# Splitting the GpSimd low-part subtraction of the weight chunks into pieces, and rewriting the engine-order planner with named turns, new instruction costs and a model of the shared VectorE/GpSimd port

A Trainium2 kernel in Tile, reviewed for correctness before it was run.

## The reference

~~~python
import math
import jax, jax.numpy as jnp
from jax import lax
import numpy as np
D_MODEL = 1024
BATCH = 1
SEQ = 512
DEPTH = 1
HEAD_DIM = 64
MIX_WIDTH = D_MODEL
N_GROUPS = 4
GROUP_WIDTH = MIX_WIDTH // N_GROUPS
HEADS_PER_GROUP = GROUP_WIDTH // HEAD_DIM
FOX_HEADS = HEADS_PER_GROUP
MOBA_HEADS = HEADS_PER_GROUP
SB_HEADS = HEADS_PER_GROUP
SWA_HEADS = HEADS_PER_GROUP
SWA_KV_HEADS = SWA_HEADS // 2
SWA_KV_WIDTH = SWA_KV_HEADS * HEAD_DIM
QUERY_BLOCK = 128
MOBA_BLOCK = 256
MOBA_TOPK = 3
MOBA_QUERY_CHUNK = 32
SWA_WINDOW = 128
NUM_BUCKETS = 32
REL_MAX_DISTANCE = 1024
RMS_EPS = 1e-6
FORGET_BIAS_INIT = 2.0
NEG_INF = -1e30
ATTN_SCALE = HEAD_DIM ** -0.5
SPLIT_SIZES = (
    GROUP_WIDTH, GROUP_WIDTH, GROUP_WIDTH, FOX_HEADS, GROUP_WIDTH,
    GROUP_WIDTH, GROUP_WIDTH, GROUP_WIDTH, GROUP_WIDTH,
    GROUP_WIDTH, GROUP_WIDTH, GROUP_WIDTH, GROUP_WIDTH,
    GROUP_WIDTH, SWA_KV_WIDTH, SWA_KV_WIDTH, GROUP_WIDTH,
)
IN_WIDTH = sum(SPLIT_SIZES)
kernel_name = 'hybrid_fox_moba_stickbreak_swa_block'
def rms_norm(x, gain):
    xf = x.astype(jnp.float32)
    y = xf * lax.rsqrt(jnp.mean(xf * xf, axis=-1, keepdims=True) + RMS_EPS)
    return (y * gain.astype(jnp.float32)).astype(x.dtype)
def split_columns(proj):
    parts, off = [], 0
    for w in SPLIT_SIZES:
        parts.append(proj[..., off:off + w])
        off += w
    return parts
def to_heads(t, n):
    b, s, _ = t.shape
    return t.reshape(b, s, n, HEAD_DIM).transpose(0, 2, 1, 3)
def from_heads(o):
    b, h, s, d = o.shape
    return o.transpose(0, 2, 1, 3).reshape(b, s, h * d)
def unblock(out):
    nb, b, h, qb, d = out.shape
    return out.transpose(1, 2, 0, 3, 4).reshape(b, h, nb * qb, d)
def rel_bucket(dist):
    max_exact = NUM_BUCKETS // 2
    d = jnp.maximum(dist, 0)
    log_ratio = jnp.log(jnp.maximum(d, 1).astype(jnp.float32) / max_exact) / math.log(REL_MAX_DISTANCE / max_exact)
    large = max_exact + (log_ratio * (NUM_BUCKETS - max_exact)).astype(jnp.int32)
    large = jnp.minimum(large, NUM_BUCKETS - 1)
    return jnp.where(d < max_exact, d, large)
def forgetting_attention(q, k, v, log_f):
    b, h, t_len, d = q.shape
    c = jnp.cumsum(log_f, axis=-1)
    pos = jnp.arange(t_len)
    def block(i):
        start = i * QUERY_BLOCK
        q_i = lax.dynamic_slice_in_dim(q, start, QUERY_BLOCK, axis=2)
        c_i = lax.dynamic_slice_in_dim(c, start, QUERY_BLOCK, axis=2)
        t = start + jnp.arange(QUERY_BLOCK)
        s = jnp.einsum('bhqd,bhkd->bhqk', q_i, k).astype(jnp.float32) * ATTN_SCALE
        s = s + c_i[..., :, None] - c[..., None, :]
        s = jnp.where(t[:, None] >= pos[None, :], s, NEG_INF)
        p = jax.nn.softmax(s, axis=-1).astype(v.dtype)
        return jnp.einsum('bhqk,bhkd->bhqd', p, v)
    return unblock(lax.map(block, jnp.arange(t_len // QUERY_BLOCK)))
def moba_attention(q, k, v, rel_bias_h):
    b, h, t_len, d = q.shape
    t_pad = -(-t_len // MOBA_BLOCK) * MOBA_BLOCK
    if t_pad != t_len:
        padw = ((0, 0), (0, 0), (0, t_pad - t_len), (0, 0))
        q, k, v = jnp.pad(q, padw), jnp.pad(k, padw), jnp.pad(v, padw)
    nblk = t_pad // MOBA_BLOCK
    k_eff = min(MOBA_TOPK, nblk)
    k_blocks = k.reshape(b, h, nblk, MOBA_BLOCK, d)
    v_blocks = v.reshape(b, h, nblk, MOBA_BLOCK, d)
    k_mean = jnp.mean(k_blocks.astype(jnp.float32), axis=3)
    gate = jnp.einsum('bhtd,bhnd->bhtn', q.astype(jnp.float32), k_mean)
    q_blk = jnp.arange(t_pad) // MOBA_BLOCK
    past = jnp.arange(nblk)[None, :] < q_blk[:, None]
    gate = jnp.where(past, gate, NEG_INF)
    _, sel = lax.top_k(gate, k_eff)
    n_valid = jnp.minimum(q_blk, k_eff)
    sel_valid = jnp.arange(k_eff)[None, :] < n_valid[:, None]
    b_idx = jnp.arange(b)[:, None, None, None]
    h_idx = jnp.arange(h)[None, :, None, None]
    h_idx5 = h_idx[..., None]
    blk_off = jnp.arange(MOBA_BLOCK)
    def chunk(ci):
        start = ci * MOBA_QUERY_CHUNK
        q_c = lax.dynamic_slice_in_dim(q, start, MOBA_QUERY_CHUNK, axis=2)
        sel_c = lax.dynamic_slice_in_dim(sel, start, MOBA_QUERY_CHUNK, axis=2)
        valid_c = lax.dynamic_slice_in_dim(sel_valid, start, MOBA_QUERY_CHUNK, axis=0)
        t = start + jnp.arange(MOBA_QUERY_CHUNK)
        k_sel = k_blocks[b_idx, h_idx, sel_c]
        v_sel = v_blocks[b_idx, h_idx, sel_c]
        s_sel = jnp.einsum('bhqd,bhqnkd->bhqnk', q_c, k_sel).astype(jnp.float32) * ATTN_SCALE
        key_pos = sel_c[..., None] * MOBA_BLOCK + blk_off
        dist = t[None, None, :, None, None] - key_pos
        s_sel = s_sel + rel_bias_h[h_idx5, rel_bucket(dist)].astype(jnp.float32)
        s_sel = jnp.where(valid_c[None, None, :, :, None], s_sel, NEG_INF)
        own_start = (start // MOBA_BLOCK) * MOBA_BLOCK
        k_own = lax.dynamic_slice_in_dim(k, own_start, MOBA_BLOCK, axis=2)
        v_own = lax.dynamic_slice_in_dim(v, own_start, MOBA_BLOCK, axis=2)
        s_own = jnp.einsum('bhqd,bhkd->bhqk', q_c, k_own).astype(jnp.float32) * ATTN_SCALE
        dist_own = t[:, None] - (own_start + blk_off)[None, :]
        s_own = s_own + rel_bias_h[:, rel_bucket(dist_own)][None].astype(jnp.float32)
        s_own = jnp.where(dist_own >= 0, s_own, NEG_INF)
        n_sel = k_eff * MOBA_BLOCK
        s_all = jnp.concatenate([s_sel.reshape(b, h, MOBA_QUERY_CHUNK, n_sel), s_own], axis=-1)
        p = jax.nn.softmax(s_all, axis=-1).astype(v.dtype)
        p_sel = p[..., :n_sel].reshape(b, h, MOBA_QUERY_CHUNK, k_eff, MOBA_BLOCK)
        p_own = p[..., n_sel:]
        return (jnp.einsum('bhqnk,bhqnkd->bhqd', p_sel, v_sel)
                + jnp.einsum('bhqk,bhkd->bhqd', p_own, v_own))
    out = unblock(lax.map(chunk, jnp.arange(t_pad // MOBA_QUERY_CHUNK)))
    return out[:, :, :t_len]
def stick_breaking_attention(q, k, v):
    b, h, t_len, d = q.shape
    pos = jnp.arange(t_len)
    def block(i):
        start = i * QUERY_BLOCK
        q_i = lax.dynamic_slice_in_dim(q, start, QUERY_BLOCK, axis=2)
        t = start + jnp.arange(QUERY_BLOCK)
        z = jnp.einsum('bhqd,bhkd->bhqk', q_i, k).astype(jnp.float32) * ATTN_SCALE
        strict = pos[None, :] < t[:, None]
        log_keep = jnp.where(strict, jax.nn.log_sigmoid(-z), 0.0)
        suffix = lax.cumsum(log_keep, axis=3, reverse=True) - log_keep
        a = jnp.where(strict, jnp.exp(jax.nn.log_sigmoid(z) + suffix), 0.0)
        return jnp.einsum('bhqk,bhkd->bhqd', a.astype(v.dtype), v)
    return unblock(lax.map(block, jnp.arange(t_len // QUERY_BLOCK)))
def swa_sink_attention(q, k, v, sinks, rel_bias_h):
    b, h, t_len, d = q.shape
    hkv = k.shape[1]
    g = h // hkv
    w = SWA_WINDOW
    nb = t_len // w
    qb = q.reshape(b, hkv, g, nb, w, d)
    def band(a):
        ab = a.reshape(b, hkv, nb, w, d)
        prev = jnp.pad(ab, ((0, 0), (0, 0), (1, 0), (0, 0), (0, 0)))[:, :, :-1]
        return jnp.concatenate([prev, ab], axis=3)
    kb, vb = band(k), band(v)
    s = jnp.einsum('bkgnqd,bknsd->bkgnqs', qb, kb).astype(jnp.float32) * ATTN_SCALE
    qi = jnp.arange(w)
    kj = jnp.arange(2 * w)
    dist = qi[:, None] + w - kj[None, :]
    bias = rel_bias_h[:, rel_bucket(dist)].astype(jnp.float32).reshape(hkv, g, 1, w, 2 * w)
    key_pos = jnp.arange(nb)[:, None] * w - w + kj[None, :]
    allowed = ((dist >= 0) & (dist < w))[None] & (key_pos >= 0)[:, None, :]
    s = jnp.where(allowed, s + bias, NEG_INF)
    sink = jnp.broadcast_to(sinks.astype(jnp.float32).reshape(1, hkv, g, 1, 1, 1), s.shape[:-1] + (1,))
    p = jax.nn.softmax(jnp.concatenate([s, sink], axis=-1), axis=-1)[..., :-1]
    o = jnp.einsum('bkgnqs,bknsd->bkgnqd', p.astype(v.dtype), vb)
    return o.reshape(b, h, t_len, d)
def hybrid_layer(x, norm_gain, w_in, b_forget, fox_qk_gain, moba_qk_gain, swa_qk_gain, sinks, w_out, rel_bias):
    hn = rms_norm(x, norm_gain)
    proj = jnp.einsum('btd,de->bte', hn, w_in)
    (fq, fk, fv, ff, fg, mq, mk, mv, mg, sq, sk, sv, sg, wq, wk, wv, wg) = split_columns(proj)
    log_f = jax.nn.log_sigmoid((ff + b_forget).astype(jnp.float32)).transpose(0, 2, 1)
    o_fox = forgetting_attention(rms_norm(to_heads(fq, FOX_HEADS), fox_qk_gain[0]),
                                 rms_norm(to_heads(fk, FOX_HEADS), fox_qk_gain[1]),
                                 to_heads(fv, FOX_HEADS), log_f)
    o_moba = moba_attention(rms_norm(to_heads(mq, MOBA_HEADS), moba_qk_gain[0]),
                            rms_norm(to_heads(mk, MOBA_HEADS), moba_qk_gain[1]),
                            to_heads(mv, MOBA_HEADS), rel_bias[:, :MOBA_HEADS].T)
    o_sb = stick_breaking_attention(to_heads(sq, SB_HEADS), to_heads(sk, SB_HEADS), to_heads(sv, SB_HEADS))
    o_swa = swa_sink_attention(rms_norm(to_heads(wq, SWA_HEADS), swa_qk_gain[0]),
                               rms_norm(to_heads(wk, SWA_KV_HEADS), swa_qk_gain[1]),
                               to_heads(wv, SWA_KV_HEADS), sinks, rel_bias[:, MOBA_HEADS:].T)
    y = jnp.concatenate([from_heads(o_fox) * jax.nn.silu(fg),
                         from_heads(o_moba) * jax.nn.silu(mg),
                         from_heads(o_sb) * jax.nn.silu(sg),
                         from_heads(o_swa) * jax.nn.silu(wg)], axis=-1)
    return x + jnp.einsum('bte,ed->btd', y, w_out)
def setup_inputs(seed: int = 0) -> dict:
    key = jax.random.key(seed)
    ks = jax.random.split(key, 10)
    x = jax.random.normal(ks[0], (BATCH, SEQ, D_MODEL), jnp.float32)
    norm_gain = 1.0 + 0.02 * jax.random.normal(ks[1], (DEPTH, D_MODEL), jnp.float32)
    w_in = jax.random.normal(ks[2], (DEPTH, D_MODEL, IN_WIDTH), jnp.float32) * D_MODEL ** -0.5
    b_forget = FORGET_BIAS_INIT + 0.1 * jax.random.normal(ks[3], (DEPTH, FOX_HEADS), jnp.float32)
    fox_qk_gain = 1.0 + 0.02 * jax.random.normal(ks[4], (DEPTH, 2, HEAD_DIM), jnp.float32)
    moba_qk_gain = 1.0 + 0.02 * jax.random.normal(ks[5], (DEPTH, 2, HEAD_DIM), jnp.float32)
    swa_qk_gain = 1.0 + 0.02 * jax.random.normal(ks[6], (DEPTH, 2, HEAD_DIM), jnp.float32)
    sinks = 0.5 * jax.random.normal(ks[7], (DEPTH, SWA_HEADS), jnp.float32)
    w_out = jax.random.normal(ks[8], (DEPTH, MIX_WIDTH, D_MODEL), jnp.float32) * MIX_WIDTH ** -0.5
    rel_bias = 0.1 * jax.random.normal(ks[9], (NUM_BUCKETS, MOBA_HEADS + SWA_HEADS), jnp.float32)
    return {'x': x, 'norm_gain': norm_gain, 'w_in': w_in, 'b_forget': b_forget,
            'fox_qk_gain': fox_qk_gain, 'moba_qk_gain': moba_qk_gain, 'swa_qk_gain': swa_qk_gain,
            'sinks': sinks, 'w_out': w_out, 'rel_bias': rel_bias}
def reference(x, norm_gain, w_in, b_forget, fox_qk_gain, moba_qk_gain, swa_qk_gain, sinks, w_out, rel_bias):
    for layer in range(DEPTH):
        x = hybrid_layer(x, norm_gain[layer], w_in[layer], b_forget[layer], fox_qk_gain[layer],
                         moba_qk_gain[layer], swa_qk_gain[layer], sinks[layer], w_out[layer], rel_bias)
    return x
_drawn_inputs = setup_inputs
def setup_inputs(seed=0):
    import zlib
    import numpy as np
    out = dict(_drawn_inputs(seed))
    spreads = {}
    factors = {'norm_gain': 6.858,
     'b_forget': 6.71,
     'fox_qk_gain': 8.0,
     'moba_qk_gain': 8.0,
     'swa_qk_gain': 8.0,
     'sinks': 8.0,
     'rel_bias': 8.0}
    for name, (base, spread) in spreads.items():
        noise = np.random.default_rng([zlib.crc32(name.encode()), seed]).standard_normal(out[name].shape)
        drawn = base * np.exp(spread * noise) if base else spread * noise
        out[name] = __import__('jax').numpy.asarray(drawn.astype(out[name].dtype))
    for name, factor in factors.items():
        out[name] = (out[name] * factor).astype(out[name].dtype)
    return out
~~~

## The kernel before

This version passed the check below.

Parts that the change does not touch are left out, as marked.

~~~python
from contextlib import ExitStack, contextmanager
import numpy as np
import concourse.bass as bass
import concourse.tile as tile
from concourse import mybir
from concourse.masks import make_identity
from concourse._compat import with_exitstack
F32 = mybir.dt.float32
F32R = mybir.dt.float32r
AF = mybir.ActivationFunctionType
ALU = mybir.AluOpType
AX = mybir.AxisListType
P = 128
T = 512
D = 1024
NT = T // P
NK = D // P
HD = 64
EPS = 1e-6
NEG = -1e30
LSIZE = 639
NRAW, NW, NV, NNAT = 3, 5, 8, 4
NPJ, NSC, NTP = 3, 2, 2
LOADS = "w0 x0 s x1 w1 x2 w2 x3 w4 w3 x4 x5 w5 x6 w6 w7 x7 q"
NORMS = "a 0 1 2 3 4 5 6 7 a a a a"
ORDER = "fvf fqk fg sg mqk mv mg wg wqkv"
REL_AT = "fg"
SQK_BANKS, R_BANK = ["sc", "tp", "tp", "pv"], "pj"
RATE, OUTU = 5.5, 1.6
POOL_LO = {1, 4, 6, 9, 10, 12, 15, 16, 17, 19, 20, 21, 23, 24, 27, 28, 30, 33, 34, 35, 36, 37,
           38}
DVE_SQ = {(1, 1), (2, 1), (3, 0), (3, 1)}
OCUT, WARM, WARM_GAPS = 2, 3, 8
TURN = {"xn": 450, "gate": 10, "qk": -170, "v": -95, "s": -20, "pt": -460, "ot": 210,
        "y": 15, "fb": 100, "w": 95, "pv": 30, "oc": 170, "nat": -10}
PATIENCE = {"Pool": 10}
BOUNDS = list(range(17)) + [21, 27, 35, 46, 59, 77, 99, 128, 166, 216, 280, 363, 470]
FQK, FVF, FG = 0, 512, 772
MQK, MV, MG = 1028, 1540, 1796
SQK, SV, SG = 2052, 2564, 2820
WQKV, WG = 3076, 3588
def _segoff(i):
    return sum(P * (NT - a) for a in range(i))
@with_exitstack
def block_kernel(ctx, tc, x, xT, w_in, w_out, small, rel, out):
    nc = tc.nc
    ctx.enter_context(nc.allow_non_contiguous_dma(reason="small vectors and bias bands"))
    slots, moved, held_back = {}, {}, {}
    @contextmanager
    def behind_loads():
        ins = nc.cur_f.blocks[-1].instructions
        n0 = len(ins)
        yield
        for i in list(ins)[n0:]:
            held_back[i.name] = wstate["load"]
    @contextmanager
    def later(n):
        ins = nc.cur_f.blocks[-1].instructions
        n0 = len(ins)
        yield
        for i in list(ins)[n0:]:
            moved[i.name] = moved.get(i.name, 0) + n
    def turn(name):
        def deco(f):
            def g(*a):
                with later(TURN.get(name, 0)):
                    return f(*a)
            return g
        return deco
    class Pool:
        def __init__(self, name, **kw):
            self.name = name
            self.pool = ctx.enter_context(tc.tile_pool(name=name, bufs=1, **kw))
        def tile(self, shape, dtype, tag, name, bufs=1):
            t = self.pool.tile(shape, dtype, tag=tag, name=name, bufs=bufs)
            slots[t.name] = (self.name + "." + tag, bufs, len(slots))
            return t
    cp, wp, sb = Pool("const"), Pool("w"), Pool("sb")
    ps = Pool("ps", space=bass.MemoryType.PSUM)
    dp = Pool("dram", space=bass.MemoryType.DRAM)
    def pj(name):
        return ps.tile([P, 512], F32, tag="pj", name=name, bufs=NPJ)
    def sc(name):
        return ps.tile([P, 512], F32, tag="sc", name=name, bufs=NSC)
    def tp(name):
        return ps.tile([P, 512], F32, tag="tp", name=name, bufs=NTP)
    def pv(name):
        return ps.tile([P, 512], F32, tag="pv", name=name, bufs=1)
    bank = {"sc": sc, "pj": pj, "tp": tp, "pv": pv}
    def hi_copy(dst, src, scale=1.0):
        nc.scalar.activation(dst, src, AF.Copy if isinstance(scale, float) else AF.Identity,
                             scale=scale)
    def lo_part(dst, src, hi, scale=1.0):
        if isinstance(scale, float) and scale == 1.0:
            nc.vector.tensor_tensor(dst, src, hi.bitcast(F32), op=ALU.subtract)
        else:
            nc.vector.scalar_tensor_tensor(dst, src, scale, hi.bitcast(F32), op0=ALU.mult,
                                           op1=ALU.subtract)
    nc.scalar.preload_act_table_set("natural_log_exp_and_others")
    sm_in = cp.tile([P, 22], F32, tag="small", name="small")
    gcol, bf, sk = sm_in[:, 0:8], sm_in[:, 8:12], sm_in[:, 12:16]
    gain = {g: sm_in[:, 16 + 2 * i:18 + 2 * i] for i, g in enumerate("fmw")}
    if WARM:
        zero = nc.const_aps.tensor(0.0, (P, P), F32)
        pt = pv("warm")
        for i in range(WARM + WARM_GAPS):
            with later(0 if i < WARM else 100000):
                nc.tensor.matmul(pt[:, :P], zero, zero, start=True, stop=True)
    ident = cp.tile([P, P], F32, tag="ident", name="ident")
    make_identity(nc, ident)
    eps = cp.tile([P, 1], F32, tag="eps", name="eps")
    nc.vector.memset(eps, EPS)
    one = cp.tile([P, 1], F32, tag="one", name="one")
    nc.vector.memset(one, 1.0)
    class WSet:
        def __init__(self, name, c0, n):
            self.name, self.c0, self.n = name, c0, n
            self.kn = 2 if n > 300 else 4 if n == 256 else 3
            self.ks = [(k, min(k + self.kn, NK)) for k in range(0, NK, self.kn)]
            self.ch = {}
        def src(self, c):
            k0, k1 = self.ks[c]
            v = w_in[k0 * P:k1 * P, self.c0:self.c0 + self.n]
            return v.rearrange("(a p) n -> p a n", p=P), (k1 - k0, self.n)
        def get(self, k):
            c, kk = k // self.kn, k % self.kn
            return self.ch[c][0][:, kk, :], self.ch[c][1][:, kk, :]
    class OSet:
        name, ks = "o", [(k, k + 1) for k in range(NK)]
        ch = {}
        def src(self, c):
            r0 = erow[eorder[c][0]] + eorder[c][1] * P
            return w_out[r0:r0 + P, None, :].rearrange("p a n -> p a n"), (1, D)
    eorder = [("s", 0), ("s", 1), ("f", 0), ("f", 1), ("m", 0), ("m", 1), ("w", 0), ("w", 1)]
    erow = {"f": 0, "m": 256, "s": 512, "w": 768}
    oset = OSet()
    order = [WSet("sv", SV, 256), WSet("sqk", SQK, 512), WSet("fqk", FQK, 512),
             WSet("fvf", FVF, 260), WSet("mqk", MQK, 512), WSet("mv", MV, 256),
             WSet("sg", SG, 256), WSet("fg", FG, 256), WSet("mg", MG, 256),
             WSet("wg", WG, 256), WSet("wqkv", WQKV, 512), oset]
    byname = {o.name: o for o in order}
    order = [byname[n] for n in ("sv sqk " + ORDER + " o").split()]
    sets = {s.name: s for s in order}
    chunks = [(s, c) for s in order for c in range(len(s.ks))]
    raws = {}
    wstate = {"raw": 0, "split": 0}
    def load_raw():
        n = wstate["raw"]
        wstate["raw"] += 1
        s, c = chunks[n]
        src, (ka, nn) = s.src(c)
        raw = wp.tile([P, 1024], F32, tag="raw", name=f"raw_{s.name}{c}", bufs=NRAW)
        rv = raw[:, :ka * nn].rearrange("p (a b) -> p a b", b=nn)
        cut = ka if n < 2 else 1
        raws[s.name, c] = rv
        return [lambda a=slice(a0, a0 + ka // cut): nc.sync.dma_start(rv[:, a], src[:, a])
                for a0 in range(0, ka, ka // cut)]
    @turn("w")
    def advance():
        n = wstate["split"]
        if n == len(chunks):
            return
        wstate["split"] += 1
        s, c = chunks[n]
        while wstate["raw"] < min(n + NRAW, len(chunks)):
            for f in load_raw():
                f()
            wstate["load"] = list(nc.cur_f.blocks[-1].instructions)[-1].name
        rv = raws.pop((s.name, c))
        nn = rv.shape[2]
        if s is oset and c >= NW:
            big = sb.tile([P, 2, D], F32R, tag="xh" if c < NW + 2 else "xl", name=f"wo{c}",
                          bufs=2)
            hi, lo = big[:, 0, :], big[:, 1, :]
        else:
            hi = wp.tile([P, 1024], F32R, tag="wh", name=f"wh_{s.name}{c}", bufs=NW)
            lo = wp.tile([P, 1024], F32R, tag="wl", name=f"wl_{s.name}{c}", bufs=NW)
        w = rv.shape[1] * nn
        hv = hi[:, :w].rearrange("p (a b) -> p a b", b=nn)
        lv = lo[:, :w].rearrange("p (a b) -> p a b", b=nn)
        ka = rv.shape[1]
        cut = ka if n < 2 else 1
        for a0 in range(0, ka, ka // cut):
            a = slice(a0, a0 + ka // cut)
            hi_copy(hv[:, a], rv[:, a])
            if n in POOL_LO:
                nc.gpsimd.tensor_tensor(lv[:, a], rv[:, a], hv[:, a].bitcast(F32),
                                        op=ALU.subtract)
            else:
                lo_part(lv[:, a], rv[:, a], hv[:, a])
        s.ch[c] = (hv, lv)
    xt = [sb.tile([P, T], F32, tag="gy", name=f"xT{k}", bufs=8) for k in range(NK)]
    xn = [[sb.tile([P, 512], F32, tag="yh", name=f"x{t}{h}", bufs=9) for h in range(2)]
          for t in range(NT)]
    first = [load_raw() for _ in range(3)]
    for n in LOADS.split():
        k = int(n[1:] or 0)
        if n[0] == "x":
            nc.sync.dma_start(xt[k], xT[k * P:(k + 1) * P, :])
# ... lines 200 to 205 left out
    def rsqrt(ms, scale, add, shape, name):
        r0 = cp.tile(shape, F32, tag="rs0" + str(shape[1]), name=f"r0{name}", bufs=2)
        m = cp.tile(shape, F32, tag="rsm" + str(shape[1]), name=f"rm{name}", bufs=2)
        u = cp.tile(shape, F32, tag="rsu" + str(shape[1]), name=f"ru{name}", bufs=2)
        nc.vector.tensor_scalar(m, ms, scale, add, op0=ALU.mult, op1=ALU.add)
        nc.scalar.activation(r0, m, AF.Ln)
        nc.scalar.activation(r0, r0, AF.Exp, scale=-0.5)
# ... lines 213 to 215 left out
    def newton(dst, r0, u):
        nc.vector.scalar_tensor_tensor(dst, u, 1.5, r0, op0=ALU.add, op1=ALU.mult)
    rx = cp.tile([P, NT], F32, tag="rx", name="rx")
    ex = cp.tile([P, NT], F32, tag="ex", name="ex")
    xh = [sb.tile([P, 4, T], F32R, tag="xh", name=f"xh{i}", bufs=2) for i in range(2)]
    xl = [sb.tile([P, 4, T], F32R, tag="xl", name=f"xl{i}", bufs=2) for i in range(2)]
    @turn("xn")
    def x_norm(t):
        ms = cp.tile([P, 2], F32, tag="xms", name=f"xms{t}", bufs=2)
        for h in range(2):
            junk = sb.tile([P, 512], F32, tag="wk", name=f"xj{t}{h}", bufs=3)
            if (t, h) in DVE_SQ:
                nc.vector.tensor_tensor_reduce(junk, xn[t][h], xn[t][h], scale=1.0, scalar=0.0,
                                               op0=ALU.mult, op1=ALU.add,
                                               accum_out=ms[:, h:h + 1])
            else:
                nc.scalar.activation(junk, xn[t][h], AF.Square, accum_out=ms[:, h:h + 1])
        nc.vector.tensor_tensor(ms[:, 0:1], ms[:, 0:1], ms[:, 1:2], op=ALU.add)
        r0, u, m = rsqrt(ms[:, 0:1], 1.0 / D, EPS, [P, 1], f"x{t}")
        newton(rx[:, t:t + 1], r0, u)
        nc.vector.tensor_scalar(ex[:, t:t + 1], m, EPS, None, op0=ALU.mult)
    @turn("x")
    def x_split(k):
        hv, lv, g = xh[k // 4][:, k % 4, :], xl[k // 4][:, k % 4, :], gcol[:, k:k + 1]
        hi_copy(hv, xt[k], g)
        lo_part(lv, xt[k], hv, g)
    rrow = cp.tile([P, T], F32, tag="rrow", name="rrow")
    def r_row():
        pt = bank[R_BANK]("rT")
        nc.tensor.transpose(pt[:NT, :P], rx, ident)
        rt = cp.tile([NT, P], F32, tag="rt", name="rt")
        nc.vector.tensor_copy(rt, pt[:NT, :P])
        rd = dp.tile([1, NT, P], F32, tag="rxd", name="rxd")
# ... lines 249 to 252 left out
    nsk = cp.tile([P, 4], F32, tag="nsk", name="nsk")
    nc.gpsimd.tensor_scalar(nsk, sk, -1.0, None, op0=ALU.mult)
    def mm3(dst, ah, al, bh, bl, first, last):
        nc.tensor.matmul(dst, ah, bh, start=first, stop=False)
        nc.tensor.matmul(dst, ah, bl, start=False, stop=False)
        nc.tensor.matmul(dst, al, bh, start=False, stop=last)
    @turn("proj")
    def proj(name, step, nsteps, natural, room=pj):
        s = sets[name]
        a = room(f"p_{name}{step}")
        if natural:
            a = a[:, :s.n]
        c = slice(step * P, (step + 1) * P)
        for k in range(NK):
            h, l = X(k)
            wh, wl = s.get(k)
            if natural:
                mm3(a, h[:, c], l[:, c], wh, wl, k == 0, k == NK - 1)
# ... lines 271 to 276 left out
    def qk_nat(g, t, a, nkv):
        nat = sb.tile([P, 512], F32, tag="nat", name=f"nat_{g}{t}", bufs=NNAT)
        nh = 4 + nkv
        av = a[:, :nh * 64].rearrange("p (h d) -> p h d", d=HD)
        sq = sb.tile([P, nh, HD], F32, tag="wk", name=f"sq_{g}{t}", bufs=3)
        nc.scalar.activation(sq, av, AF.Square)
        ms = cp.tile([P, nh], F32, tag="qms", name=f"qms_{g}{t}", bufs=2)
# ... lines 284 to 299 left out
    def v_split(g, j, a):
        vt = sb.tile([P, 512], F32R, tag="v", name=f"v_{g}{j}", bufs=NV)
# ... lines 302 to 307 left out
    LO_, UP = slice(0, 64), slice(64, 128)
# ... lines 309 to 311 left out
    for pr in range(2):
        for h, other in enumerate((UP, LO_)):
            kk[pr, h] = sb.tile([P, 2, T], F32R, tag=f"k{pr}{h}", name=f"k{pr}{h}")
            nc.gpsimd.memset(kk[pr, h][other, 1, :].bitcast(F32), 0.0)
    @turn("qk")
    def q_pair(g, pr, pt):
        s = HD ** -0.5 if g == "s" else gain[g][:, 0:1]
        Q = []
        for h, (mine, other) in enumerate(((LO_, UP), (UP, LO_))):
            q = sb.tile([P, T], F32R, tag="qs", name=f"qs_{g}{pr}{h}", bufs=4)
# ... lines 322 to 326 left out
    def k_pair(g, pr, pt):
        s = 1.0 if g == "s" else gain[g][:, 1:2]
        for h, (mine, other) in enumerate(((LO_, UP), (UP, LO_))):
            kh, kl = kk[pr, h][:, 0, :], kk[pr, h][:, 1, :]
            hi_copy(kh[mine], pt[mine], sl(s, mine))
            lo_part(kl[mine], pt[mine], kh[mine], sl(s, mine))
            hi_copy(kh[other], pt[mine], sl(s, mine))
        return [kk[pr, h] for h in range(2)]
    @turn("qk")
    def k_shared(g, kv, pt):
        s = gain[g][:, 1:2]
# ... lines 338 to 341 left out
    def qk_heads(g, src, nkv):
# ... lines 343 to 345 left out
        for pr in range(2):
            pt = []
            for c0, n in ((pr * P, "q"), (256 + pr * P, "k")):
                a = tp(f"{n}T_{g}{pr}")
                for t in range(NT):
                    nc.tensor.transpose(a[:, t * P:(t + 1) * P], src[t][:, c0:c0 + P], ident)
                pt.append(a)
            Q = q_pair(g, pr, pt[0])
            K = (k_pair if nkv == 4 else k_shared)(g, pr, pt[1])
# ... lines 355 to 357 left out
    ytile = {}
    @turn("pv")
    def finish_head(g, h, pt_, V, vcol):
        acc = pv(f"o_{g}{h}")
        js = list(range(NT - 1, -1, -1))
        for n, j in enumerate(js):
# ... lines 364 to 366 left out
            nc.tensor.matmul(dst, lhs, th, start=(n == 0), stop=False, skip_group_check=True)
            nc.tensor.matmul(dst, lhs, tl, start=False, stop=(n == len(js) - 1),
                             skip_group_check=True)
        return acc
    @turn("oc")
    def out_half(g, h, acc):
        if h % 2 == 0:
            held[g, h // 2] = sb.tile([P, T], F32, tag="yh", name=f"oc_{g}{h // 2}", bufs=9)
        oc = held[g, h // 2]
        main, low = (slice(0, 64), slice(64, 128)) if h % 2 == 0 else (slice(64, 128),
                                                                       slice(0, 64))
        lc = sb.tile([P, T], F32, tag="lc", name=f"lc_{g}{h}", bufs=1)
        nc.scalar.activation(lc[main], acc[low], AF.Copy)
        nc.vector.tensor_tensor(oc[main], acc[main], lc[main], op=ALU.add)
    @turn("y")
    def pair_out(g, pr, oc):
        e = (g, pr)
        nc.gpsimd.tensor_tensor(oc, oc, gates[e], op=ALU.mult)
        yh = sb.tile([P, T], F32R, tag="yh", name=f"yh_{g}{pr}", bufs=9)
        yl = sb.tile([P, T], F32R, tag="gy", name=f"yl_{g}{pr}", bufs=8)
        hi_copy(yh, oc)
        lo_part(yl, oc, yh)
        ytile[e] = (yh, yl)
    @turn("s")
    def scores(g, h, i, n, Q, K):
        c = slice(i * P, (i + 1) * P)
        k = slice(i * P, i * P + n)
        s = sc(f"s_{g}{h}{i}")
        if n == P:
# ... lines 396 to 400 left out
        nc.tensor.matmul(s, Q[:, c], K[:, 1, k], start=False, stop=True)
        return s, None
    def pt_tiles(g, h, pm, blocks):
        res = {}
        for j in range(NT - 1, -1, -1):
            isee = [i for i in range(j + 1) if j - i < blocks[i][1]]
            n = len(isee) * P
            pt = tp(f"pT_{g}{h}{j}")[:, :n]
            for a, i in enumerate(isee):
                o = blocks[i][0] + (j - i) * P
                nc.tensor.transpose(pt[:, a * P:(a + 1) * P], pm[:, o:o + P], ident)
            th = sb.tile([P, n], F32R, tag=f"pth{j}", name=f"pth_{g}{h}{j}", bufs=1)
            tl = sb.tile([P, n], F32R, tag=f"ptl{j}", name=f"ptl_{g}{h}{j}", bufs=1)
            with later(TURN.get("pt", 0)):
                hi_copy(th, pt)
                lo_part(tl, pt, th)
            res[j] = (th, tl, (isee[0], isee[-1] + 1))
            yield res
    def softmax_head(g, h, Q, K, V, vcol, bias, nblk):
        pm = sb.tile([P, 1280], F32, tag="pm", name=f"pm_{g}{h}", bufs=2)
        off, blocks = 0, {}
        for i in range(NT):
            w = nblk(i)
# ... lines 424 to 427 left out
            b = bias(i, n)
            if s2 is not None:
                nc.vector.tensor_tensor(seg, s2, b, op=ALU.add)
                b = seg
            nm = cp.tile([P, 1], F32, tag="nm", name=f"nm_{g}{h}{i}", bufs=4)
            sm = cp.tile([P, 1], F32, tag="sm", name=f"sm_{g}{h}{i}", bufs=4)
            init = nsk[:, h:h + 1] if g == "w" else 3.0e38
            nc.vector.tensor_tensor_reduce(seg, s, b, scale=-1.0, scalar=init,
                                           op0=ALU.add, op1=ALU.min, accum_out=nm)
            nc.scalar.activation(seg, seg, AF.Exp, scale=-1.0, bias=nm, accum_out=sm)
            if g == "w":
                es = cp.tile([P, 1], F32, tag="es", name=f"es_{g}{h}{i}", bufs=2)
                nc.scalar.activation(es, sk[:, h:h + 1], AF.Exp, bias=nm)
                nc.vector.tensor_tensor(sm, sm, es, op=ALU.add)
            nc.vector.reciprocal(sm, sm)
            nc.vector.tensor_scalar(seg, seg, sm, None, op0=ALU.mult)
            off += n
            yield
# ... lines 446 to 449 left out
    def sb_head(g, h, Q, K, V, vcol):
        pm = sb.tile([P, 1280], F32, tag="pm", name=f"pm_{g}{h}", bufs=2)
        blocks = {}
        for i in range(NT):
# ... lines 454 to 457 left out
            w = sb.tile([P, T], F32, tag="wk", name=f"l_{h}{i}", bufs=3)
            l = w[:, :n]
            if z2 is not None:
                zs = w[:, P:2 * P]
                nc.scalar.activation(zs, z2, AF.Copy)
                nc.vector.tensor_tensor(zs, z, zs, op=ALU.add)
                z = zs
            seg = pm[:, off:off + n]
            nc.scalar.activation(l, z, AF.Abs)
            nc.scalar.activation(l, l, AF.Exp, scale=-1.0)
            nc.scalar.activation(l, l, AF.Ln, bias=one)
            nc.vector.scalar_tensor_tensor(l, z, 0.0, l, op0=ALU.max, op1=ALU.add)
            nc.gpsimd.affine_select(l[:, :P], l[:, :P], pattern=[[1, P]], base=-1,
                                    channel_multiplier=-1, compare_op=ALU.is_ge, fill=0.0)
            nc.vector.tensor_tensor_scan(seg, l, l, 0.0, ALU.add, ALU.bypass)
            nc.vector.tensor_tensor(seg, z, seg, op=ALU.subtract)
            nc.gpsimd.affine_select(seg[:, :P], seg[:, :P], pattern=[[1, P]], base=-1,
                                    channel_multiplier=-1, compare_op=ALU.is_ge, fill=NEG)
            nc.scalar.activation(seg, seg, AF.Exp)
# ... lines 477 to 483 left out
    def attention(g, nats, V, nkv):
        if g != "s":
            nc.gpsimd.tensor_scalar(gain[g][:, 0:1], gain[g][:, 0:1], HD ** -0.5, None,
                                    op0=ALU.mult)
        if g == "f":
# ... lines 489 to 513 left out
    fsp = cp.tile([P, NT, 4], F32, tag="fsp", name="fsp")
    scol = cp.tile([P, NT, 4], F32, tag="scol", name="scol")
    fxb = {}
    fbc = {}
    def fox_prep():
        v = cp.tile([P, NT, 4], F32, tag="fv", name="fv")
        nc.vector.tensor_tensor(v, fsp, bf[:, None, :].to_broadcast([P, NT, 4]), op=ALU.add)
        nc.vector.tensor_scalar(v, v, -1.0, None, op0=ALU.mult)
        l = cp.tile([P, NT, 4], F32, tag="fl", name="fl")
# ... lines 523 to 529 left out
        row = sb.tile([4, T], F32, tag="lc", name="frow")
        nc.vector.tensor_copy(row, pt[:4, :])
        S = sb.tile([4, T], F32, tag="fxb0", name="fS")
# ... lines 533 to 535 left out
        sd = dp.tile([4, T], F32, tag="sd", name="sd")
# ... lines 537 to 544 left out
    def fox_bias(h):
        bc = sb.tile([P, T], F32, tag="band", name=f"fbc{h}", bufs=2)
        nc.sync.dma_start(bc, fbc["sd"][h:h + 1, :].to_broadcast([P, T]))
        for i in range(NT):
            n = (NT - i) * P
            b = sb.tile([P, n], F32, tag=f"fxb{i}", name=f"fxb{h}{i}", bufs=1)
# ... lines 551 to 556 left out
    rd1 = dp.tile([8, LSIZE], F32, tag="rd1", name="rd1")
    wide = {"m": LSIZE, "w": 383}
    rd = {g: dp.tile([P, 4, n], F32, tag="rd" + g, name="rd" + g) for g, n in wide.items()}
    def rel_rows():
        re = cp.tile([8, 32], F32, tag="re", name="re")
        nc.sync.dma_start(re, rel)
        row = sb.tile([8, T], F32, tag="fxb0", name="relrow")
        neg = sb.tile([8, 127], F32, tag="fxb1", name="relneg")
# ... lines 565 to 575 left out
    def load_band(g, h, n, tag, bufs=1):
        b = sb.tile([P, n], F32, tag=tag, name=f"band_{g}{h}", bufs=bufs)
# ... lines 578 to 605 left out
    def gate_step(g, e):
        a = proj(g + "g", e, 2, False)
        gt = sb.tile([P, T], F32, tag="gy", name=f"gate_{g}{e}", bufs=8)
# ... lines 609 to 615 left out
    V = {g: [] for g in "sfmw"}
# ... lines 617 to 638 left out
    for e in range(4):
        p = proj("sqk", e, 4, False, bank[SQK_BANKS[e]])
        a = sb.tile([P, T], F32, tag="wk", name=f"sqk{e}", bufs=3)
# ... lines 642 to 665 left out
    for n in ORDER.split():
# ... lines 667 to 677 left out
        else:
# ... lines 679 to 684 left out
            if "v" in n:
                state["ready"].add(g)
    while state["queue"][0] != "w":
        attend(1)
        y_some()
    while wstate["split"] < len(chunks):
        advance()
    for t in range(NT):
        xr = wp.tile([P, D], F32, tag="raw", name=f"xr{t}", bufs=NRAW)
        nc.sync.dma_start(xr, x[t * P:(t + 1) * P, :])
        for half in range(2):
            c = slice(half * 512, (half + 1) * 512)
            a = out_tile(t, c, range(6), f"o1{t}{half}")
            if t < 2:
                if not xres:
                    big = sb.tile([P, 4, 512], F32, tag="xl", name="part", bufs=2)
                part = big[:, 2 * t + half, :]
            else:
                part = sb.tile([P, 512], F32, tag="nat", name=f"part{t}{half}", bufs=NNAT)
            nc.vector.tensor_tensor(part, a, xr[:, c], op=ALU.add)
            xres[t, half] = part
            attend(OUTU)
# ... lines 707 to 709 left out
    for t in range(NT):
        for half in range(2):
            o = xres[t, half]
            cut = 512 // OCUT if t == NT - 1 and half else 512
            for c0 in range(0, 512, cut):
                c = slice(half * 512 + c0, half * 512 + c0 + cut)
                a = out_tile(t, c, range(6, 8), f"o2{t}{half}{c0}")
                ov = o[:, c0:c0 + cut]
                nc.vector.tensor_tensor(ov, a, ov, op=ALU.add)
                nc.sync.dma_start(out[t * P:(t + 1) * P, c], ov)
    order_engines(tc, slots, moved, held_back)
_LAT = {("Activation", "Activation"): 143, ("Activation", "DVE"): 145, ("Activation", "PE"): 217,
        ("Activation", "Pool"): 170, ("DVE", "Activation"): 128, ("DVE", "DVE"): 127,
        ("DVE", "PE"): 202, ("DVE", "Pool"): 155, ("PE", "Activation"): 197, ("PE", "DVE"): 196,
        ("PE", "PE"): 0, ("Pool", "Activation"): 80, ("Pool", "DVE"): 84, ("Pool", "Pool"): 88,
        ("Pool", "PE"): 150}
class _Access:
    def __init__(self, ap, slots):
        ten = ap.tensor
        dims = [tuple(d) for d in ap.ap]
        self.name = ten.name
        self.tag, self.bufs, self.born = slots.get(ten.name, ("dram", 0, 0))
        self.psum = self.tag.startswith("ps.")
        self.dram = self.tag.startswith("dram")
        self.parts = dims[0][1]
        self.cols = int(np.prod([c for _, c in dims[1:]]))
        if self.dram:
            self.p0, self.p1, self.runs = 0, 1, [(0, 1 << 40)]
        else:
            self.p0, f0 = divmod(ap.offset, int(np.prod(list(ten.shape)[1:])))
            self.p1 = self.p0 + self.parts
            steps = [d for d in dims[1:] if d[0]]
            n = steps.pop()[1] if steps and steps[-1][0] == 1 else 1
            at = [f0]
            for s, c in steps:
                at = [b + s * j for b in at for j in range(c)]
            self.runs = [(b, b + n) for b in at]
    def meets(self, o):
        return (self.p0 < o.p1 and o.p0 < self.p1
                and any(a < d and c < b for a, b in self.runs for c, d in o.runs))
class _Step:
    def __init__(self, k, ins, slots):
        self.k, self.ins = k, ins
        self.eng = str(ins.engine).split(".")[-1]
        self.kind = type(ins).__name__[4:]
        self.func = str(getattr(ins, "func", "")).split(".")[-1]
        get = lambda l: [_Access(a.bass_ap, slots) for a in l or ()
                         if getattr(a, "bass_ap", None) is not None]
        self.reads, self.writes = get(ins.ins), get(ins.outs)
        self.ends = set()
        self.starts = set()
        self.extra = 0
    def cost(self):
        n = self.writes[0].cols if self.writes else 1
        if self.eng == "PE":
            if "const" in self.reads[0].name:
                return n * 8 / 2.4
            if "float32r" in str(self.ins.ins[0].dtype):
                return n / 2.4 + 2.5
            return (2 if any("ident" in a.name for a in self.reads) else 4) * n / 2.4 + 2.5
        if self.kind == "DMACopy":
            return 1040 if self.eng == "Pool" else 60
        if self.eng == "Activation":
            if self.kind == "LoadActFuncSet":
                return 1283
            return (n * 0.8333 + (51 if self.reads[0].psum else 94) + self.extra
                    + 93 * (len(self.reads) - 1) + 94 * (len(self.writes) - 1))
        if self.eng == "DVE":
            m = max([n] + [a.cols for a in self.reads])
            if self.kind == "Reciprocal":
                return 75
            if self.kind == "TensorScalarPtr":
                if len(self.reads) == 3:
                    return m * 1.0417 + 130
                if (m > 16 and len(self.reads) == 2 and self.reads[1].cols == 1
                        and not any(a.psum for a in self.reads)):
                    return m * 0.52 + 130
            return m * 1.0417 + 69
        if self.eng == "Pool":
            if self.kind == "TensorTensor":
                return n * 2.08 + 158
            if self.kind == "TensorScalarAffineSelect":
                return n * 0.83 + 138
            return n * 0.833 + (244 if len(self.reads) > 1 else 142)
        return 50
def _steps(nc, slots):
    steps = []
    for ins in nc.cur_f.blocks[-1].instructions:
        kind = type(ins).__name__
        if not kind.startswith("BassTile") and kind != "InstRegisterMove":
            steps.append(_Step(len(steps), ins, slots))
    seen, users = {}, {}
    for s in steps:
        both = [(False, a) for a in s.reads] + [(True, a) for a in s.writes]
        for wr, a in both:
            for o, owr, b in seen.get(a.name, ()):
                if a.psum and o.eng != s.eng or (wr or owr) and a.meets(b):
                    s.ends.add(o.k)
        for wr, a in both:
            seen.setdefault(a.name, []).append((s, wr, a))
            if a.bufs:
                users.setdefault((a.tag, a.born), []).append((s.k, a.bufs, a.psum))
    tags = {}
    for (tag, born), u in sorted(users.items()):
        tags.setdefault(tag, []).append(u)
        by = {}
        for k in sorted({k for k, _, _ in u}):
            by.setdefault(steps[k].eng, []).append(k)
        for l in by.values():
            for p, q in zip(l, l[1:]):
                steps[q if u[0][2] else l[-1]].starts.add(p)
    for us in tags.values():
        for p, q in zip(us, us[1:]):
            p, q = min(p)[0], min(q)[0]
            if p != q:
                steps[q].starts.add(p)
        bufs = us[0][0][1]
        for old, new in zip(us, us[bufs:]):
            olds = {k for k, _, _ in old}
            for k in {k for k, _, _ in new}:
                steps[k].ends |= olds - {k}
    silu = load = None
    plain = []
    for s in steps:
        if s.eng != "Activation":
            continue
        if s.kind == "LoadActFuncSet":
            if silu is not None:
                s.ends.add(silu.k)
            load, plain = s, []
        elif s.func == "Silu":
            if silu is None:
                s.extra = 1283
                s.ends |= set(plain)
            else:
                s.ends.add(silu.k)
            silu = s
        elif s.func in ("Exp", "Ln"):
            if load is not None:
                s.ends.add(load.k)
            plain.append(s.k)
    return steps
def order_engines(tc, slots, moved, held_back):
    steps = _steps(tc.nc, slots)
    at = {s.ins.name: s.k for s in steps}
    for n, load in held_back.items():
        if n in at:
            steps[at[n]].starts.add(at[load])
    after = [[] for _ in steps]
    behind = [[] for _ in steps]
    open_ = [0] * len(steps)
    ready = [0.0] * len(steps)
    for s in steps:
        for k in s.ends:
            after[k].append(s.k)
        s.starts -= s.ends
        for k in s.starts:
            behind[k].append(s.k)
        open_[s.k] = len(s.ends) + len(s.starts)
    free, can, queue, rings = {}, {}, 0.0, []
    last = {}
    for s in steps:
        free[s.eng] = 600.0
        can.setdefault(s.eng, [])
        if not open_[s.k]:
            can[s.eng].append(s.k)
    info = mybir.DependencyInfo(mybir.DependencyClass.NoSync, mybir.DependencyReason.DATA)
    prio = [s.k + moved.get(s.ins.name, 0) for s in steps]
    for _ in steps:
        t, e = min((max(free[e], ready[k]), e) for e in can for k in can[e])
        _, k, t = min((prio[k], k, max(free[e], ready[k])) for k in can[e]
                      if max(free[e], ready[k]) <= t + PATIENCE.get(e, 0))
        s = steps[k]
        can[s.eng].remove(k)
        if s.eng in last:
            tc.add_manual_dep(s.ins, last[s.eng].ins.name, info, reason="order")
        last[s.eng] = s
        src, end = s.eng, t + s.cost()
        free[s.eng] = end
        if s.kind == "DMACopy":
            big = max(a.cols * a.parts for a in s.reads + s.writes)
            if s.eng == "Pool":
                queue = max(t + 1680, queue) + big * 4 / 360.0
            else:
                if len(rings) > 7:
                    t = max(t, rings[-8] + 620)
                free[s.eng] = t + 475
                queue = max(t + 1130, queue) + big * 4 / 360.0
                rings.append(queue)
            src, end = "DMA", queue
        def release(ks, at, wait):
            for n in ks:
                e = steps[n].eng
                d = 0 if not wait else 900 if src == "DMA" else _LAT.get((src, e), 150)
                ready[n] = max(ready[n], at + d)
                open_[n] -= 1
                if not open_[n]:
                    can[e].append(n)
        release(after[k], end, True)
        release(behind[k], t, False)
def kernel(**inputs):
    import concourse.bacc as bacc
    from concourse.bass_utils import run_bass_kernel_spmd as run
    f = lambda n: np.asarray(inputs[n], dtype=np.float32)
    arrays = {
        "x": f("x")[0, ::-1],
        "xT": f("x")[0, ::-1].T,
        "w_in": f("w_in")[0],
        "w_out": f("w_out")[0],
        "small": np.concatenate(
            [f("norm_gain")[0].reshape(NK, P).T, np.tile(f("b_forget"), (P, 1)),
             np.tile(f("sinks"), (P, 1))]
            + [np.tile(f(g)[0].T, (2, 1)) for g in ("fox_qk_gain", "moba_qk_gain",
                                                     "swa_qk_gain")], axis=1),
        "rel": np.roll(f("rel_bias").T, 4, axis=0),
    }
    arrays = {k: np.ascontiguousarray(v) for k, v in arrays.items()}
    nc = bacc.Bacc("TRN2", target_bir_lowering=False, num_devices=1)
    args = [nc.dram_tensor("in_" + k, v.shape, F32, kind="ExternalInput").ap()
            for k, v in arrays.items()]
    args.append(nc.dram_tensor("out_0", (T, D), F32, kind="ExternalOutput").ap())
    with tile.TileContext(nc) as tc:
        block_kernel(tc, *args)
    r = run(nc, [{"in_" + k: v for k, v in arrays.items()}], core_ids=[0])
    return np.ascontiguousarray(r.results[0]["out_0"][::-1])[None]
~~~

## The change

Long GpSimd subtractions hold the SBUF port that VectorE also needs, so the weight low parts are now computed in pieces of at most `PIECE` columns. The planner learns of that port, gets costs closer to measurement, and becomes a pure function `_plan` that takes the turns and patience as arguments. Instructions are tagged with turn names instead of summed numbers, so the same step list can be planned again with other settings. `order_engines` then pins each engine to the planned order as before.

~~~diff
--- before.py
+++ after.py
@@ -28,12 +28,13 @@
 SQK_BANKS, R_BANK = ["sc", "tp", "tp", "pv"], "pj"
 RATE, OUTU = 5.5, 1.6
 POOL_LO = {1, 4, 6, 9, 10, 12, 15, 16, 17, 19, 20, 21, 23, 24, 27, 28, 30, 33, 34, 35, 36, 37,
            38}
+PIECE = 260
 DVE_SQ = {(1, 1), (2, 1), (3, 0), (3, 1)}
 OCUT, WARM, WARM_GAPS = 2, 3, 8
 TURN = {"xn": 450, "gate": 10, "qk": -170, "v": -95, "s": -20, "pt": -460, "ot": 210,
-        "y": 15, "fb": 100, "w": 95, "pv": 30, "oc": 170, "nat": -10}
+        "gap": 100000, "y": 15, "fb": 100, "w": 95, "pv": 30, "oc": 170, "nat": -10}
 PATIENCE = {"Pool": 10}
 BOUNDS = list(range(17)) + [21, 27, 35, 46, 59, 77, 99, 128, 166, 216, 280, 363, 470]
 FQK, FVF, FG = 0, 512, 772
 MQK, MV, MG = 1028, 1540, 1796
@@ -53,18 +54,18 @@
         yield
         for i in list(ins)[n0:]:
             held_back[i.name] = wstate["load"]
     @contextmanager
-    def later(n):
+    def later(name):
         ins = nc.cur_f.blocks[-1].instructions
         n0 = len(ins)
         yield
         for i in list(ins)[n0:]:
-            moved[i.name] = moved.get(i.name, 0) + n
+            moved[i.name] = moved.get(i.name, ()) + (name,)
     def turn(name):
         def deco(f):
             def g(*a):
-                with later(TURN.get(name, 0)):
+                with later(name):
                     return f(*a)
             return g
         return deco
     class Pool:
@@ -103,9 +104,9 @@
     if WARM:
         zero = nc.const_aps.tensor(0.0, (P, P), F32)
         pt = pv("warm")
         for i in range(WARM + WARM_GAPS):
-            with later(0 if i < WARM else 100000):
+            with later("warm" if i < WARM else "gap"):
                 nc.tensor.matmul(pt[:, :P], zero, zero, start=True, stop=True)
     ident = cp.tile([P, P], F32, tag="ident", name="ident")
     make_identity(nc, ident)
     eps = cp.tile([P, 1], F32, tag="eps", name="eps")
@@ -183,10 +184,13 @@
         for a0 in range(0, ka, ka // cut):
             a = slice(a0, a0 + ka // cut)
             hi_copy(hv[:, a], rv[:, a])
             if n in POOL_LO:
-                nc.gpsimd.tensor_tensor(lv[:, a], rv[:, a], hv[:, a].bitcast(F32),
-                                        op=ALU.subtract)
+                for k in range(a.start, a.stop):
+                    for c0 in range(0, nn, PIECE):
+                        q = (slice(None), k, slice(c0, min(c0 + PIECE, nn)))
+                        nc.gpsimd.tensor_tensor(lv[q], rv[q], hv[q].bitcast(F32),
+                                                op=ALU.subtract)
             else:
                 lo_part(lv[:, a], rv[:, a], hv[:, a])
         s.ch[c] = (hv, lv)
     xt = [sb.tile([P, T], F32, tag="gy", name=f"xT{k}", bufs=8) for k in range(NK)]
@@ -410,9 +414,9 @@
                 o = blocks[i][0] + (j - i) * P
                 nc.tensor.transpose(pt[:, a * P:(a + 1) * P], pm[:, o:o + P], ident)
             th = sb.tile([P, n], F32R, tag=f"pth{j}", name=f"pth_{g}{h}{j}", bufs=1)
             tl = sb.tile([P, n], F32R, tag=f"ptl{j}", name=f"ptl_{g}{h}{j}", bufs=1)
-            with later(TURN.get("pt", 0)):
+            with later("pt"):
                 hi_copy(th, pt)
                 lo_part(tl, pt, th)
             res[j] = (th, tl, (isee[0], isee[-1] + 1))
             yield res
@@ -758,16 +762,23 @@
         self.reads, self.writes = get(ins.ins), get(ins.outs)
         self.ends = set()
         self.starts = set()
         self.extra = 0
+        self.scan = (self.kind == "TensorScalarPtr" and len(self.reads) == 2
+                     and self.reads[1].cols > 1 and self.reads[0].name == self.reads[1].name)
+        streams = [a for a in self.reads if not a.psum
+                   and (a.cols > 1 or self.writes[0].cols == 1)]
+        self.port = self.eng == "Pool" and self.kind != "DMACopy" or self.eng == "DVE" and (
+            len(streams) > 1 or self.kind in ("TensorScalarPtr", "TensorCopy")
+            and len(streams) == 1 and not any(a.psum for a in self.reads + self.writes))
     def cost(self):
         n = self.writes[0].cols if self.writes else 1
         if self.eng == "PE":
             if "const" in self.reads[0].name:
                 return n * 8 / 2.4
             if "float32r" in str(self.ins.ins[0].dtype):
-                return n / 2.4 + 2.5
-            return (2 if any("ident" in a.name for a in self.reads) else 4) * n / 2.4 + 2.5
+                return n * 0.422 + 11
+            return 112 if any("ident" in a.name for a in self.reads) else n * 4 / 2.4 + 11
         if self.kind == "DMACopy":
             return 1040 if self.eng == "Pool" else 60
         if self.eng == "Activation":
             if self.kind == "LoadActFuncSet":
@@ -777,8 +788,12 @@
         if self.eng == "DVE":
             m = max([n] + [a.cols for a in self.reads])
             if self.kind == "Reciprocal":
                 return 75
+            if self.scan:
+                return m * 2.083 + 67
+            if self.kind == "CustomDveAnt" and len(self.reads) == 3:
+                return m * 1.0417 + 132
             if self.kind == "TensorScalarPtr":
                 if len(self.reads) == 3:
                     return m * 1.0417 + 130
                 if (m > 16 and len(self.reads) == 2 and self.reads[1].cols == 1
@@ -786,11 +801,11 @@
                     return m * 0.52 + 130
             return m * 1.0417 + 69
         if self.eng == "Pool":
             if self.kind == "TensorTensor":
-                return n * 2.08 + 158
+                return n * 2.2 + 150
             if self.kind == "TensorScalarAffineSelect":
-                return n * 0.83 + 138
+                return n * 0.83 + 187
             return n * 0.833 + (244 if len(self.reads) > 1 else 142)
         return 50
 def _steps(nc, slots):
     steps = []
@@ -848,45 +863,47 @@
             if load is not None:
                 s.ends.add(load.k)
             plain.append(s.k)
     return steps
-def order_engines(tc, slots, moved, held_back):
-    steps = _steps(tc.nc, slots)
+def _plan(steps, moved, held_back, turn, patience):
     at = {s.ins.name: s.k for s in steps}
-    for n, load in held_back.items():
-        if n in at:
-            steps[at[n]].starts.add(at[load])
     after = [[] for _ in steps]
     behind = [[] for _ in steps]
     open_ = [0] * len(steps)
     ready = [0.0] * len(steps)
     for s in steps:
         for k in s.ends:
             after[k].append(s.k)
-        s.starts -= s.ends
-        for k in s.starts:
+        starts = s.starts - s.ends
+        if s.ins.name in held_back:
+            starts.add(at[held_back[s.ins.name]])
+        for k in starts:
             behind[k].append(s.k)
-        open_[s.k] = len(s.ends) + len(s.starts)
+        open_[s.k] = len(s.ends) + len(starts)
     free, can, queue, rings = {}, {}, 0.0, []
-    last = {}
+    port = {"Pool": 0.0, "DVE": 0.0}
+    other = {"Pool": "DVE", "DVE": "Pool"}
     for s in steps:
         free[s.eng] = 600.0
         can.setdefault(s.eng, [])
         if not open_[s.k]:
             can[s.eng].append(s.k)
-    info = mybir.DependencyInfo(mybir.DependencyClass.NoSync, mybir.DependencyReason.DATA)
-    prio = [s.k + moved.get(s.ins.name, 0) for s in steps]
+    prio = [s.k + sum(turn.get(n, 0) for n in moved.get(s.ins.name, ())) for s in steps]
+    def start(e, k):
+        t = max(free[e], ready[k])
+        return max(t, port[other[e]]) if steps[k].port else t
+    plan = []
     for _ in steps:
-        t, e = min((max(free[e], ready[k]), e) for e in can for k in can[e])
-        _, k, t = min((prio[k], k, max(free[e], ready[k])) for k in can[e]
-                      if max(free[e], ready[k]) <= t + PATIENCE.get(e, 0))
+        t, e = min((start(e, k), e) for e in can for k in can[e])
+        _, k, t = min((prio[k], k, start(e, k)) for k in can[e]
+                      if start(e, k) <= t + patience.get(e, 0))
         s = steps[k]
         can[s.eng].remove(k)
-        if s.eng in last:
-            tc.add_manual_dep(s.ins, last[s.eng].ins.name, info, reason="order")
-        last[s.eng] = s
         src, end = s.eng, t + s.cost()
+        plan.append((s, t, end))
         free[s.eng] = end
+        if s.port:
+            port[s.eng] = end
         if s.kind == "DMACopy":
             big = max(a.cols * a.parts for a in s.reads + s.writes)
             if s.eng == "Pool":
                 queue = max(t + 1680, queue) + big * 4 / 360.0
@@ -906,8 +923,16 @@
                 if not open_[n]:
                     can[e].append(n)
         release(after[k], end, True)
         release(behind[k], t, False)
+    return plan
+def order_engines(tc, slots, moved, held_back):
+    info = mybir.DependencyInfo(mybir.DependencyClass.NoSync, mybir.DependencyReason.DATA)
+    last = {}
+    for s, _, _ in _plan(_steps(tc.nc, slots), moved, held_back, TURN, PATIENCE):
+        if s.eng in last:
+            tc.add_manual_dep(s.ins, last[s.eng].ins.name, info, reason="order")
+        last[s.eng] = s
 def kernel(**inputs):
     import concourse.bacc as bacc
     from concourse.bass_utils import run_bass_kernel_spmd as run
     f = lambda n: np.asarray(inputs[n], dtype=np.float32)
~~~

## The check

The check is the build for the chip, then a run in the instruction-level simulator with its race detector on. The run must end, and the outputs must be finite and agree with the reference within bounds. The ways it can end:

A. it passes
B. a data race: two accesses to the same memory (SBUF, PSUM or DRAM) that nothing orders, a PSUM bank conflict among them
C. a semaphore race: a wait that different increments can meet, or an increment or clear that is not ordered with a wait and can change what the wait sees
D. deadlock or hang: instructions wait on each other for ever, whether the build finds the cycle, the simulator stops, or the run times out
E. NaN or inf turns up in an output or on the way
F. wrong values: finite, but they differ from the reference by more than the check allows
G. a read of memory that was never written or still holds another tile's data, or an access out of bounds
H. the build refuses the kernel: no space, an operand or instruction that the hardware rules do not allow, or a check of the builder such as low-precision accumulation
I. the chip stops the program with an error

## The review, before the run

**Piece coverage.** `a` is `slice(a0, a0 + ka // cut)`, so `range(a.start, a.stop)` visits each row once.
- For `nn` = 256 or 260 there is one piece per row. For 512 the pieces are 0:260 and 260:512. For 1024 they are three of 260 and one of 244.
- `min(c0 + PIECE, nn)` closes the tail, so every byte of `lv` that `s.get(k)` later hands to a matmul is written.
- For n = 1, `cut` equals `ka`, each slice is one row, and the work is the same as before.
- The new loop names `k`, `c0` and `q` do not disturb `c` or `s`, so `s.ch[c]` still stores under the right key.
- `lv[q]` indexes like `[:, kk, :]` in `get`, and the `bitcast(F32)` is the one used before.

**Ordering of the pieces.** Each piece reads `rv` and `hv` and writes a disjoint run of `lv`. Tile records each access, so the raw slot is released only after the last piece, and each matmul waits for the pieces it reads. The values are bit-identical.

**Planner graph.** `ends` and `starts` are built by unchanged code in `_steps`. Splitting one node into several keeps every edge direction, so no new cycle appears.
- A `held_back` load may now sit in both `ends` and `starts`. It is then counted twice in `open_` and released twice, through `after` and `behind`, so the count still reaches zero.
- Every step is picked only at `open_ == 0`. The manual edges therefore follow one linear order that respects data, slot and table-load edges.

**Slots under the new order.** This place deserves the least trust, because costs and port waits move many instructions.
- First writes of one tag stay chained by `steps[q].starts.add(p)`.
- All users of tile i+bufs still wait for all users of tile i (`steps[k].ends |= olds - {k}`). At most bufs−1 older tiles are alive when a new one starts.
- A deadlock would need a Tile dependency that `_Access.meets` misses. DRAM is treated as whole tensors and PSUM is serialized across engines, so the model leans to the safe side.

**PSUM.** Users of a PSUM tile on one engine remain chained in code order. `start` flags and accumulation order within a bank cannot change, whatever the costs say. The PSUM page of the Trainium skill says a first matmul clears the bits of the whole bank in the quadrants it writes; each tile here owns a full 512-column bank.
- The warm and gap matmuls hold the single `pv` slot. The next `pv` tile (`sqk` step 3) waits for all of them, as before.

**Python details.**
- `later(name)` stores tuples and the sum in `prio` gives the old numbers. "warm" is absent from `TURN` and counts 0; "gap" is 100000.
- `self.writes[0]` in `streams` is reached only for a one-column read, and every reading instruction in view has an output.
- `port[other[e]]` is looked up only when `steps[k].port` is true, which means Pool or DVE.
- The generators read `t` before it is reassigned, and the candidate giving the minimum always passes the filter.

**Activation tables.** Silu and Exp/Ln stay separated by the edges at the end of `_steps`, which the plan obeys.

**Space.** No tile, tag or buffer count changes.

Chances: A 90, B 1, C 1, D 4, E 0.5, F 1, G 0.5, H 1.5, I 0.5.

Forecast: A

## The result

The version deadlocked.

~~~text
DeadlockException: Deadlock detected!
Tile raw_wg1_2080 (needed by I-2081, InstDMACopy from kernel.py::157) is waiting for a slot of tag 'raw' of pool 'w' (bufs=3); all of that tag's slots are held by raw_mg0_1685, raw_mg1_2053, raw_wg0_2065.
Tile p_mg0_2285 (needed by I-2286, InstMatmult from kernel.py::260) is waiting for a slot of tag 'pj' of pool 'ps' (bufs=3); all of that tag's slots are held by p_mv1_2186, p_mv2_2214, p_mv3_2242.
If the tiles on a line above must be live at the same time, raise bufs= for their tag or give some of them another tag.
  line 956, in kernel: with tile.TileContext(nc) as tc:
~~~

## The repair

A later version passed the same check. Against the failing version:

~~~diff
--- before.py
+++ after.py
@@ -821,18 +821,21 @@
                 if a.psum and o.eng != s.eng or (wr or owr) and a.meets(b):
                     s.ends.add(o.k)
         for wr, a in both:
             seen.setdefault(a.name, []).append((s, wr, a))
             if a.bufs:
                 users.setdefault((a.tag, a.born), []).append((s.k, a.bufs, a.psum))
     tags = {}
     for (tag, born), u in sorted(users.items()):
         tags.setdefault(tag, []).append(u)
+        ks = sorted({k for k, _, _ in u})
+        for k in ks[1:]:
+            steps[k].starts.add(ks[0])
         by = {}
         for k in sorted({k for k, _, _ in u}):
             by.setdefault(steps[k].eng, []).append(k)
         for l in by.values():
             for p, q in zip(l, l[1:]):
                 steps[q if u[0][2] else l[-1]].starts.add(p)
     for us in tags.values():
         for p, q in zip(us, us[1:]):
             p, q = min(p)[0], min(q)[0]
~~~

## Why

**Fault.** The planner's chain of first writes orders one user of each new tile behind the tile before it in its tag, and the change gave a low-part tile several independent writers.

Between successive tiles of a tag, `_steps` takes `min(p)[0], min(q)[0]` and adds `steps[q].starts.add(p)`. That binds the user that comes first in code, and no other. Inside an SBUF tile, `steps[q if u[0][2] else l[-1]].starts.add(p)` holds back only the last user on each engine. For SBUF, data edges need `meets`, and disjoint pieces do not meet.

**Chunk count.** sv is 0–1, sqk 2–5, fvf 6–8, fqk 9–12, fg 13–14, sg 15–16, mqk 17–20, mv 21–22, mg 23–24 and wg 25–26. `POOL_LO` holds 23 and 24 but not 22. So mv1's low part is written by VectorE, and mg0's by GpSimd in four pieces (four rows of 256 columns).

- Row 0 of mg0's `wl` tile must start after mv1's `lo_part` has started.
- Row 3 must start after rows 0 to 2.
- Rows 1 and 2 have neither edge. They need only mg0's `hi_copy`, its raw data and the old slot.

When VectorE is late, the plan may therefore put row 1 ahead of row 0, and `add_manual_dep` pins GpSimd to that order. Tile hands a tag's slots out at first writes taken in code order, so the pinned order and the allocation order can contradict each other. Before the change, every chunk from 2 on had one low-part writer, so no low-part tile of those chunks could be inverted in this way.

**The message, in code order.** `advance` for chunk n loads chunk n+2. So raw_mg0 comes from trip 21, raw_mg1 from 22, raw_wg0 from 23 and raw_wg1 from 24. The ids fit: 2065−2053 = 12 across trip 22, and 2080−2065 = 15 across trip 23, which has three more pieces.

raw_mg0's readers, the `hi_copy` and pieces of trip 23, stand before I-2081. The later I-2081 waits for one of the three raw tiles before it. Likewise p_mv1 to p_mv3 stand before I-2286, which waits for their read-out. Both slot waits point backwards in code, so the cycle must be closed by the pinned engine orders. A stuck mg0 piece would keep raw_mg0 held and stall everything behind it on GpSimd. The projections' read-out could then stall behind that work or behind the missing load.

**Repair.** `for k in ks[1:]: steps[k].starts.add(ks[0])` makes every other user of a tile start after its code-first user. The tag chain then governs the whole tile. The added edges run forward in code, and the repaired version built and passed. The repair cures this class of inversion rather than quieting the tool. The repair leaves the pieces, the costs, the port model, the turn names and the split into `_plan` as they were; costs and port only decide which order comes out.

**Not settled.**
- No plan is printed, so the inverted tile is inferred. Another SBUF tile with several writers could be meant.
- Tile may make the other pieces wait for row 0, or may refuse row 1 until mv1's tile is written. If p_mv0 used the default `room=pj`, it was already released when p_mv3 got a slot, so mv1's low part existed. That speaks against the second reading for mg0.
- The exact chain from GpSimd to the read-out of p_mv1 is not shown.
- The pieces without the new costs, or the costs without the pieces, were not run.

## On a chip

The build raised the exception at `with tile.TileContext(nc) as tc:`, so no program existed to run on a chip. By the code, the pieces write disjoint columns and could run in any order once placed, so the contradiction inferred above lies between the pinned order and slot allocation.

## The review in hindsight

The review pointed at the right place, "Slots under the new order", and then closed it with "First writes of one tag stay chained by `steps[q].starts.add(p)`." It assumed that the code-first user of a tile is also the first one in the plan. The code says `min(q)[0]`, which is one instruction, while the change had just split a single write into up to four.

Listing the edges of one split chunk would have shown the gap: row 0 has the tag edge, row 3 has the `l[-1]` edges, and rows 1 and 2 have neither. Chunk 23 follows chunk 22, which is not in `POOL_LO`, so row 0 waits on mv1's `lo_part` on VectorE while rows 1 and 2 do not.

Two supporting sentences could not carry the conclusion. "Splitting one node into several keeps every edge direction, so no new cycle appears" is about the planner's own graph, which indeed has no cycle; the cycle arises once its order is imposed on Tile. "A deadlock would need a Tile dependency that `_Access.meets` misses" was close: the slot rule is a dependency that `meets` does not carry, and the chain over code-first users stood in for its order of first writes.

The checks of piece coverage, of the `held_back` double count and of the turn names are not contradicted by the run or the repair.

## What to carry to other kernels

When one write to a tile is split into several disjoint writes, list again every ordering rule that names "the first user" or "the last user" of that tile, and check that the middle pieces obey it too. If a hand-made engine order is imposed on Tile, check whether it places any user of a tile ahead of its code-first user. A planner whose own graph has no cycle can still yield an order that slot allocation cannot follow.
